# A change to a kernel

A Trainium2 kernel in raw Bass. Each change is traced through the code before it is run; then its result is given, and at the end why.

## The inputs

From the reference program:

~~~python
D_MODEL = 1024
BATCH = 1
SEQ = 1024
DEPTH = 1
GRID_W = 64
CTX_LEN = 256
N_HEADS = 8
N_KV_HEADS = 2
HEAD_DIM = 128
Q_PER_KV = N_HEADS // N_KV_HEADS
ATTN_WIDTH = N_HEADS * HEAD_DIM
KV_WIDTH = N_KV_HEADS * HEAD_DIM
WINDOW = 128
BLOCK = 128
ROPE_THETA = 10000.0
D_RNN = D_MODEL
N_LRU_BLOCKS = 16
LRU_BLOCK = D_RNN // N_LRU_BLOCKS
LRU_C = 8.0
LRU_CONV_W = 4
LRU_CONV_LEFT = 2
N_DIRS = 2
D_FF = 3 * D_MODEL
FFN_CONV_W = 3
N_MOD = 6
EPS = 1e-6
NEG_INF = -1e30
IN_SPLITS = (D_RNN, D_RNN, ATTN_WIDTH, KV_WIDTH, KV_WIDTH, D_MODEL, D_MODEL)
D_IN = sum(IN_SPLITS)
kernel_name = 'hybrid_rglru_swa_convffn_prefix_dit'
_drawn_inputs = setup_inputs
def setup_inputs(seed: int = 0) -> dict:
    key = jax.random.key(seed)
    ks = jax.random.split(key, 32)
    def nrm(k, shape, scale):
        return jax.random.normal(k, shape, jnp.float32) * scale
    u = jax.random.uniform(ks[14], (DEPTH, N_DIRS, D_RNN), jnp.float32, 0.9, 0.999)
    a0 = u ** (1.0 / LRU_C)
    return {
        'x': nrm(ks[0], (BATCH, SEQ, D_MODEL), 1.0),
        'c': nrm(ks[1], (BATCH, D_MODEL), 1.0),
        'ctx': nrm(ks[2], (BATCH, CTX_LEN, D_MODEL), 1.0),
        'c_ctx': nrm(ks[3], (D_MODEL,), 1.0),
        'w_mod': nrm(ks[4], (DEPTH, D_MODEL, N_MOD * D_MODEL), 0.5 * D_MODEL ** -0.5),
        'b_mod': nrm(ks[5], (DEPTH, N_MOD * D_MODEL), 0.02),
        'norm1_w': 1.0 + nrm(ks[6], (DEPTH, D_MODEL), 0.02),
        'w_in': nrm(ks[7], (DEPTH, D_MODEL, D_IN), D_MODEL ** -0.5),
        'lru_conv_w': nrm(ks[8], (DEPTH, LRU_CONV_W, D_RNN), LRU_CONV_W ** -0.5),
        'lru_conv_b': nrm(ks[9], (DEPTH, D_RNN), 0.02),
        'gate_a_w': nrm(ks[10], (DEPTH, N_DIRS, N_LRU_BLOCKS, LRU_BLOCK, LRU_BLOCK), LRU_BLOCK ** -0.5),
        'gate_a_b': nrm(ks[11], (DEPTH, N_DIRS, D_RNN), 0.02),
        'gate_x_w': nrm(ks[12], (DEPTH, N_DIRS, N_LRU_BLOCKS, LRU_BLOCK, LRU_BLOCK), LRU_BLOCK ** -0.5),
        'gate_x_b': nrm(ks[13], (DEPTH, N_DIRS, D_RNN), 0.02),
        'lru_lambda': jnp.log(a0) - jnp.log1p(-a0),
        'sink_logit': nrm(ks[15], (DEPTH, N_HEADS), 0.5),
        'w_o_rnn': nrm(ks[16], (DEPTH, D_RNN, D_MODEL), D_RNN ** -0.5),
        'w_o_attn': nrm(ks[17], (DEPTH, ATTN_WIDTH, D_MODEL), ATTN_WIDTH ** -0.5),
        'w_out': nrm(ks[18], (DEPTH, D_MODEL, D_MODEL), D_MODEL ** -0.5),
        'norm2_w': 1.0 + nrm(ks[19], (DEPTH, D_MODEL), 0.02),
        'w_up': nrm(ks[20], (DEPTH, D_MODEL, 2 * D_FF), D_MODEL ** -0.5),
        'ffn_conv_w': nrm(ks[21], (DEPTH, FFN_CONV_W, 2 * D_FF), FFN_CONV_W ** -0.5),
        'ffn_conv_b': nrm(ks[22], (DEPTH, 2 * D_FF), 0.02),
        'w_down': nrm(ks[23], (DEPTH, D_FF, D_MODEL), D_FF ** -0.5),
        'final_norm_w': 1.0 + nrm(ks[24], (D_MODEL,), 0.02),
    }
def setup_inputs(seed=0):
    import zlib
    import numpy as np
    out = dict(_drawn_inputs(seed))
    spreads = {}
    factors = {'ctx': 2.918,
     'norm1_w': 6.571,
     'gate_a_b': 21.744,
     'gate_x_b': 8.0,
     'sink_logit': 8.0,
     'norm2_w': 8.0,
     'ffn_conv_b': 8.0,
     'final_norm_w': 8.028}
    for name, (base, spread) in spreads.items():
        noise = np.random.default_rng([zlib.crc32(name.encode()), seed]).standard_normal(out[name].shape)
        drawn = base * np.exp(spread * noise) if base else spread * noise
        out[name] = __import__('jax').numpy.asarray(drawn.astype(out[name].dtype))
    for name, factor in factors.items():
        out[name] = (out[name] * factor).astype(out[name].dtype)
    return out
~~~

## The kernel

This version passes the check below. Parts that the changes do not touch are left out, as marked.

~~~python
import numpy as np
import concourse.bass as bass
from concourse import mybir
from contextlib import ExitStack
P = 128
D_MODEL, SEQ, CTX = 1024, 1024, 256
GRID_W, N_HEADS, HEAD_DIM, N_KV = 64, 8, 128, 2
Q_PER_KV = N_HEADS // N_KV
KV_WIDTH = N_KV * HEAD_DIM
D_FF = 3 * D_MODEL
LRU_C, N_MOD = 8.0, 6
EPS, NEG = 1e-6, -1e30
ROPE_THETA = 10000.0
KC = D_MODEL // P
XT = SEQ // P
TT = XT + CTX // P
ALL = CTX + SEQ
HALF = 512
FC = D_FF // P
KQ = KC // 2
# ... lines 21 to 55 left out
    before = np.where(k >= q, 0.0, NEG).astype(np.float32)
    after = np.where(k <= q, 0.0, NEG).astype(np.float32)
    return np.stack([before, after], 1)
def build(nc, D, out):
# ... lines 60 to 62 left out
    mult, add, sub = ALU.mult, ALU.add, ALU.subtract
    SCALE = float(HEAD_DIM) ** -0.5
    CONST = 16512
    RING = CONST + 5888
    HX = RING + 6 * 4096
    B = HX + 65536
    at = {}
    def sb(name, off, shape, dt=f32):
        at[name] = (off, off + (2 if dt == bf16 else 4) * int(np.prod(shape[1:])))
        assert at[name][1] <= 229368, name
        return nc.alloc_sbuf_tensor_at(name, shape, dt, offset=off)
# ... lines 74 to 79 left out
    ident = const("ident", [P, P])
    ones = const("ones", [P, P])
    pcol = const("pcol", [P, N_COL])
    msum = const("msum", [P, 2, 2, KC])
    mod = const("mod", [P, 2, 2, KC])
# ... lines 85 to 87 left out
    lru = const("lru", [P, 8, 2 * KC])
    decay = const("decay", [P, 2, 2 * KC])
    ss = const("ss", [P, TT])
    rms = const("rms", [P, TT])
    rstd0 = const("rstd0", [P, TT])
    sink = const("sink", [P, N_HEADS])
    nsink = const("nsink", [P, N_HEADS])
    epsc = const("epsc", [P, 1])
# ... lines 96 to 106 left out
    hx_hi = sb("hx_hi", HX, [P, KC, SEQ], f32r)
    hx_lo = sb("hx_lo", HX + 32768, [P, KC, SEQ], f32r)
    xraw = sb("xraw", HX + 32768, [P, KC, SEQ])
    xsq = sb("xsq", HX, [P, KC, SEQ])
    wmod_at = [(o, o + 4096) for o in (B, B + 8192, B + 16384, B + 24576, B + 49152, B + 57344, B + 65536, B + 73728)]
    wmod_at[3] = (B + 24576, B + 45056)
    wmod = [[sb(f"wmod{k}_{j}", wmod_at[k][j], [P, D_MODEL]) for j in range(2)] for k in range(KC)]
# ... lines 114 to 117 left out
    silu = [sb(f"silu{e}", B + 81920 + 4096 * e, [P, D_MODEL]) for e in range(2)]
    sgm = [sb(f"sgm{e}", B + 95232 + 4096 * e, [P, D_MODEL]) for e in range(2)]
    rstd_x = sb("rstd_x", B + 90112, [P, SEQ])
    rstd_c = sb("rstd_c", B + 94208, [P, CTX])
# ... lines 122 to 127 stand in the diff
    kout = [sb(f"kout{s}", B + 49152 + 8192 * s, [P, ALL]) for s in range(N_KV)]
    vx = sb("vx", B + 8192, [P, XT, KV_WIDTH])
    vctx = sb("vctx", B + 65536, [P, CTX // P, KV_WIDTH])
# ... lines 131 to 215 left out
    fnrow = sb("fnrow", HX + 32768, [P, D_MODEL])
    osq = sb("osq", HX + 36864, [P, D_MODEL])
    k_d = nc.dram_tensor("k_scratch", [N_KV, P, ALL], f32).ap()
    v_d = nc.dram_tensor("v_scratch", [P, TT, KV_WIDTH], f32).ap()
    in_rest = D["mod_rest"]
# ... lines 221 to 225 left out
    with ctx:
        acc = [ctx.enter_context(nc.psum_tensor(f"acc{s}", [P, SEQ], f32)) for s in range(2)]
        gp = ctx.enter_context(nc.psum_tensor("gp", [P, 4 * HALF], f32))
        names = """c_loaded par_loaded c_sig silu_ready lru_e lru_w consts_set sq_done x_root rstd_done xs_done
        mod_sum mod_add mod_ready hx_m_c hx_hi_c hx_lo_c hx_hi_x hx_lo_x kw_hi_s kw_ready k_full k_read c_sum c_root
        v_full v_read cx_full cx_read rc_full rc_read ctx_loaded late_loaded sq_pair row_loaded row_sig row_silu passed_act
        acc_full k_rope ksv_stored ctx_centre rest_acc rest_ready
# ... lines 233 to 251 stand in the diff
        AT = {name: count for name, (_, count) in LATER.items()}
        x_loaded = [ctx.enter_context(nc.semaphore(f"x_loaded{s}")) for s in range(KC)]
# ... lines 254 to 256 left out
        acc_read = [ctx.enter_context(nc.semaphore(f"acc_read{s}")) for s in range(2)]
# ... lines 258 to 273 left out
        def full(eng, a0, per=0, i=0):
            wait(eng, S["acc_full"], a0 + 1 + per * i)
        def slot_read(eng, a0, per=0, i=0):
            wait(eng, acc_read[a0 % 2], a0 // 2 + 1 + per // 2 * i)
# ... lines 278 to 329 left out
        def pt_bank(j):
            b = j % 3
            return acc[b // 2][:, HALF * (b % 2):HALF * (b % 2 + 1)]
        att_out = acc[1][:, HALF:SEQ]
        stat = [acc[A_ST2 % 2][:, HALF * h:HALF * (h + 1)] for h in range(2)]
        early_columns, late_columns = gp[:, HALF:HALF + 16], [gp[:, HALF * (2 + h):HALF * (2 + h) + 16] for h in range(2)]
        def block_base(n, u):
            if not isinstance(n, int) or 0 < n < XT - 1:
# ... lines 338 to 341 left out
        def _(sp):
            sp.dma_start(silu[0][:, :], D["c"].to_broadcast([P, D_MODEL])).then_inc(S["c_loaded"], 16)
            sp.dma_start(silu[1][:, :], D["c_ctx"].rearrange("(o n) -> o n", o=1).to_broadcast([P, D_MODEL])).then_inc(S["c_loaded"], 16)
            sp.dma_start(pcol[:, :], D["columns"]).then_inc(S["par_loaded"], 16)
# ... lines 346 to 351 stand in the diff
            load_mod(0)
            def load_w(src, n0, kc=KC, per=0, i=0):
# ... lines 354 to 356 left out
            w_in, w_or, w_oa, w_out, w_up = (D[n] for n in ("w_in", "w_o_rnn", "w_o_attn", "w_out", "w_up"))
            w_dn = D["w_down"]
# ... lines 359 to 366 left out
            for k in range(1, KC - 1):
                load_mod(k)
# ... lines 369 to 375 stand in the diff
                load_w(col(w_in, COL_R, n), W_RC + n)
            sp.wait_ge(S["mod_sum"], 2 * KC + 6)
            sp.dma_start(cosA[:, :], D["rope_cos"]).then_inc(S["rope_loaded"], 16)
            sp.dma_start(sinA[:, :], D["rope_sin"]).then_inc(S["rope_loaded"], 16)
            def load_gates(c, waits):
                if waits is not None:
                    wait(sp, S["g_ready"], waits)
                for b in range(2):
                    for q, name in ((0, "gate_a_w"), (2, "gate_x_w")):
                        src = D[name][0].rearrange("d n k m -> k n d m")
# ... lines 386 to 422 left out
            sp.dma_start(cosQ[:, :], D["rope_cos"]).then_inc(S["rope_loaded"], 16)
            sp.dma_start(sinQ[:, :], D["rope_sin"]).then_inc(S["rope_loaded"], 16)
            sp.dma_start(masks[:, :, :], D["masks"]).then_inc(S["late_loaded"], 16)
# ... lines 426 to 503 left out
            def up_step(e, i):
# ... lines 505 to 514 left out
                else:
                    for q in range(2):
                        sp.wait_ge(g_stored[q], GS_AT + 16 * (FC // 2 - 1))
                    for k in range(PK):
                        if k % 2 == 0:
                            sp.wait_ge(S["up_full"], AT["up_full"] + 7 * (NWP - 1) + k // 2 + 1)
# ... lines 521 to 525 left out
            sp.wait_ge(S["up_full"], AT["up_full"] + 7 * NWP)
            for m in range(4):
                sp.dma_start(x1t[m][:, :], x1_d[m]).then_inc(S["x1_loaded"], 16)
            store_row(FC - 1, 0)
            for m in range(4, KC):
                sp.dma_start(x1t[m][:, :], x1_d[m]).then_inc(S["x1_loaded"], 16)
            for q in range(PIECES):
# ... lines 533 to 548 left out
                else:
                    sp.dma_start(fnrow[:, :], D["final_norm_w"].rearrange("(o n) -> o n", o=1).to_broadcast([P, D_MODEL]))\
                        .then_inc(S["fn_loaded"], 16)
# ... lines 552 to 554 left out
            for e in range(2):
                sp.wait_ge(out_stored[e], 16 * XT // 2)
        @block.gpsimd
        def _(pool):
            def ones_of(k):
                return ones[:, :].rearrange("p (o n) -> p o n", o=1).to_broadcast([P, k, P])
            def split_w(n0, kc=KC, last_use=None, per=0, i=0):
                s = n0 % 2
                wait(pool, w_loaded[s], 16 * (n0 // 2 + 1) + 16 * (per // 2) * i)
                if last_use is not None:
                    full(pool, last_use, per, i)
# ... lines 566 to 569 left out
            nc.gpsimd.memset(ones[:, :], 1.0).then_inc(S["consts_set"], 1)
            nc.gpsimd.memset(epsc[:, :], EPS).then_inc(S["consts_set"], 1)
            def low_w(n):
# ... lines 573 to 578 stand in the diff
                pool.wait_ge(S["kw_hi_s"], s + 1)
                nc.gpsimd.tensor_tensor(kw_lo[s][:, :, :], kraw[s][:, :, :], kw_hi[s][:, :, :], sub).then_inc(S["kw_ready"], 1)
            pool.wait_ge(S["mod_sum"], 4 * KC)
# ... lines 582 to 688 left out
            def add_square(m):
                pool.wait_ge(S["sqx_done"], m + 1)
                if m == 0:
                    nc.gpsimd.tensor_scalar(ssum[:, :], sqb[:, :], 1.0, None, mult).then_inc(S["ssx_done"], 1)
                else:
                    pool.wait_ge(S["ssx_done"], m)
                    nc.gpsimd.tensor_tensor(ssum[:, :], ssum[:, :], sqb[:, :], add).then_inc(S["ssx_done"], 1)
# ... lines 696 to 703 left out
        def _(pe):
            mm = nc.tensor.matmul
# ... lines 706 to 713 left out
            def half(a0, n0, h, x_h, x_l, kc=KC, width=HALF, paced=None):
                s = n0 % 2
                o = acc[a0 % 2][:, HALF * h:HALF * h + width]
# ... lines 717 to 724 left out
            def product(a0, n0, x_h, x_l, kc=KC, per=0, i=0, paced=None):
                weights(n0, per, i)
                slot_free(a0, per, i)
# ... lines 728 to 738 stand in the diff
                    if o < 2:
                        pe.wait_ge(S["kw_ready"], o + 1)
# ... lines 741 to 750 left out
            for k in range(KC - 2):
                pe.wait_ge(S["hx_lo_x"], k + 1)
                for o in (2, 3, 0, 1):
                    first_part(k, o)
            for outs in ((2, 3), (0,), (1,)):
                for k in (KC - 2, KC - 1):
                    pe.wait_ge(S["hx_lo_x"], k + 1)
                    for o in outs:
                        first_part(k, o)
            pe.wait_ge(S["k_read"], 1)
            pe.wait_ge(S["sq_done"], KC + 1)
# ... lines 762 to 770 left out
            for j in range(XT // 2):
                if j == 1:
                    pe.wait_ge(S["k_read"], 2)
# ... lines 774 to 777 left out
                last.then_inc(S["v_full"], 1)
            pe.wait_ge(S["hx_lo_c"], 2)
# ... lines 780 to 815 left out
            def first_step():
# ... lines 817 to 823 left out
                part, s = slice(HALF, SEQ), W_S1 % 2
# ... lines 825 to 869 left out
            def branch_part(row, w_h, w_l, k, h):
                part = slice(HALF * h, HALF * (h + 1))
# ... lines 872 to 990 left out
            for ks in (range(KC - 1), range(KC - 1, KC)):
                for h in range(2):
                    part = slice(HALF * h, HALF * (h + 1))
# ... lines 994 to 1044 left out
            def fast_pair(e, i):
                w = 2 * i + e
                begin = isinstance(w, int) and w == 1
                for f, blk in enumerate((B11, T2, T3, T1, B21, T4, B22)):
# ... lines 1049 to 1063 left out
                    last.then_inc(S["up_full"], 1)
# ... lines 1065 to 1102 left out
        def _(act):
            def act_of(o, x, f, **kw):
                return nc.scalar.activation(o, x, f, **kw)
# ... lines 1106 to 1108 left out
            def high_w(n0, sem=None, value=0):
# ... lines 1110 to 1112 left out
                act_of(whi[n0 % 2][:, :, :], wst[n0 % 2][:, :, :], ACT.Copy).then_inc(S["w_hi"], 1)
            row_sigmoid(0)
            row_sigmoid(1)
            act.wait_ge(S["consts_set"], 2)
            act.wait_ge(S["lru_e"], 1)
            act_of(lru[:, 1, :], lru[:, 0, :], ACT.Exp, scale=-1.0).then_inc(S["lru_e"], 1)
# ... lines 1119 to 1131 stand in the diff
                act_of(kw_hi[s][:, :, :], kraw[s][:, :, :], ACT.Copy).then_inc(S["kw_hi_s"], 1)
            def modulated(k):
                act.wait_ge(S["xs_done"], k + 1)
# ... lines 1135 to 1140 stand in the diff
            def key_row(kh):
                act.wait_ge(S["k_full"], kh + 1)
# ... lines 1143 to 1146 left out
                act_of(kf[kh][:, :], first_out[kh], ACT.Copy).then_inc(S["k_read"], 1)
            def key_swap(kh):
                act.wait_ge(S["k_read"], kh + 1)
# ... lines 1150 to 1158 left out
            act_of(rstd_c[:, :], gp[:, 0:CTX], ACT.Sqrt, scale=1.0 / D_MODEL, bias=epsc[:, 0:1]).then_inc(S["c_root"], 1)
            def value_rows(j):
                act.wait_ge(S["v_full"], j + 1)
                act.wait_ge(S["mod_sum"], 2 * KC + 4)
                act_of(vx[:, 2 * j:2 * j + 2, :], v_bank(j).rearrange("p (t n) -> p t n", t=2), ACT.Copy).then_inc(S["v_read"], 1)
            for k in range(KC):
# ... lines 1165 to 1172 left out
                if k % KQ == KQ - 1:
                    act.wait_ge(S["hx_m_c"], k + 1)
                    act_of(hc_hi[:, k - KQ + 1:k + 1, :], craw[:, k - KQ + 1:k + 1, :], ACT.Copy).then_inc(S["hx_hi_c"], 1)
# ... lines 1176 to 1184 left out
            act_of(xc[0][:, CTX:], acc[1][:, :], ACT.Identity, scale=lcw(2, 0), bias=colat(pcol, C_LCB, 0)).then_inc(S["xc_centre"], 1)
            act.wait_ge(S["cx_full"], 1)
            act_of(vctx[:, :, :], gp[:, HALF:2 * HALF].rearrange("p (t n) -> p t n", t=2), ACT.Copy).then_inc(S["cx_read"], 1)
# ... lines 1188 to 1194 left out
            for kh in range(N_KV):
                ins = act_of(kout[kh][:, 0:CTX], gp[:, 2 * HALF + CTX * kh:2 * HALF + CTX * (kh + 1)], ACT.Copy)
            ins.then_inc(S["cx_read"], 1)
            def context_centre(c, e):
                act.wait_ge(S["rc_full"], c + 1)
                act_of(xc[e][:, 0:CTX], rc_bank, ACT.Identity, scale=lcw(2, c), bias=colat(pcol, C_LCB, c)).then_inc(S["ctx_centre"], 1)
# ... lines 1201 to 1206 left out
            def centre(c, e):
# ... lines 1208 to 1211 left out
                full(act, A_S1, 2, c)
                act.sem_inc(S["passed_act"], 1)
                act_of(xc[e][:, CTX:], acc[1][:, :], ACT.Identity, scale=lcw(2, c), bias=colat(pcol, C_LCB, c))\
                    .then_inc(S["xc_centre"], 1)
            def gate_sigmoid(c, q):
# ... lines 1217 to 1219 left out
                    act.wait_ge(S["m_done" if is_r else "b_done"], 2 * c - 1 + d)
                dst, base = (sr[d], C_GAB) if is_r else (si[d], C_GXB)
                act_of(dst[:, :], gp[:, 0:ALL], ACT.Sigmoid, bias=colat(pcol, base + KC * d, c)).then_inc(S["gate_read"], 1)
# ... lines 1223 to 1228 stand in the diff
                    act.wait_ge(S["ex_done"], 2 * c + d + 1)
                    act_of(qq[d][:, :], aa[d][:, :], ACT.Square).then_inc(S["sq2_done"], 1)
                    act_of(sr[d][:, :], sr[d][:, :], ACT.Tanh, scale=colat(decay[:, 1, :], KC * d, c)).then_inc(S["th_done"], 1)
            def roots(c):
                for d in range(2):
                    act.wait_ge(S["m_done"], 2 * c + d + 1)
                    act_of(qq[d][:, :], qq[d][:, :], ACT.Sqrt).then_inc(S["root_done"], 1)
            def gelu(c):
                full(act, A_S1 + 1, 2, c)
                dst = Y[:, c, :] if isinstance(c, int) else Y[:, ds(c, 1), :].rearrange("p o n -> p (o n)")
                act_of(dst, acc[0][:, :], ACT.Gelu_apprx_tanh).then_inc(acc_read[0], 1)
# ... lines 1240 to 1271 left out
            def high(dst, src, sem, c):
                act_of(dst[:, c, :], src[:, c, :], ACT.Copy).then_inc(S[sem], 1)
            def high_row(c):
                act_of(r_hi[c][:, :], Y[:, c, :], ACT.Copy).then_inc(S["y_hi_s"], 1)
            def merge_gate(a0, m, s, before):
# ... lines 1277 to 1279 left out
                act_of(sg[s][:, :], acc[1][:, :], ACT.Sigmoid).then_inc(acc_read[1], 1)
# ... lines 1281 to 1435 left out
            for h in range(2):
# ... lines 1437 to 1440 left out
                part = slice(HALF * h, HALF * (h + 1))
# ... lines 1442 to 1446 left out
            for h in range(2):
                for k in range(KC):
                    act.wait_ge(S["n2_a"], KC * h + k + 1)
                    act_of(x_block[(k // KQ, h)][0][:, k % KQ, :], yq[:, k, HALF * h:HALF * (h + 1)], ACT.Identity,
                           bias=rest[:, 1, k:k + 1]).then_inc(S["n2_hi"], 1)
# ... lines 1452 to 1567 left out
            for t in range(XT):
# ... lines 1569 to 1573 left out
                act_of(rms[:, t:t + 1], ss[:, t:t + 1], ACT.Sqrt, scale=1.0 / D_MODEL, bias=epsc[:, 0:1]).then_inc(S["o_rms"], 1)
        @block.vector
        def _(dve):
            v = nc.vector
            links = [0]
            def link(ins):
                links[0] += 1
                ins.then_inc(S["dve_link"], 1)
                dve.wait_ge(S["dve_link"], links[0])
# ... lines 1583 to 1586 left out
                return tile[:, c, c0:c1] if isinstance(c, int) else tile[:, ds(c, 1), c0:c1].rearrange("p o n -> p (o n)")
            dve.wait_ge(S["par_loaded"], 16 * 2)
            lam = pcol[:, C_LAM:C_LAM + 2 * KC]
# ... lines 1590 to 1609 stand in the diff
            def modulation(k, e, between=None):
                n = 2 * KC * e + 2 * k
                if e == 0:
# ... lines 1613 to 1621 left out
                bias = pcol[:, C_BMOD:C_BMOD + 2 * KC].rearrange("p (j k) -> p j k", j=2)
                v.tensor_tensor(mod[:, e, :, k:k + 1], msum[:, e, :, k:k + 1], bias[:, :, k:k + 1], add).then_inc(S["mod_add"], 1)
                dve.wait_ge(S["mod_add"], KC * e + k + 1)
                v.scalar_tensor_tensor(out=mod[:, e, 1, k:k + 1], in0=mod[:, e, 1, k:k + 1], scalar=1.0,
# ... lines 1626 to 1656 stand in the diff
                scaled(k)
            dve.wait_ge(S["silu_ready"], 2)
            modulation(0, 1, between=KC - 1)
            modulation(1, 1)
            for n in range(W_V, W_RC):
                dve.wait_ge(S["w_hi"], n + 1)
                v.tensor_tensor(wlo[n % 2][:, :, :], wst[n % 2][:, :, :], whi[n % 2][:, :, :], sub).then_inc(S["w_ready"], 1)
            for k in range(2, 5):
# ... lines 1665 to 1671 stand in the diff
                part = slice(KQ * half, KQ * (half + 1))
                dve.wait_ge(S["hx_hi_c"], half + 1)
                v.tensor_tensor(hc_lo[:, part, :], craw[:, part, :], hc_hi[:, part, :], sub).then_inc(S["hx_lo_c"], 1)
# ... lines 1675 to 1678 left out
            def taps(dst, src, n, w_at, last_sem, lk):
                for j, sh in ((0, -2), (1, -1), (3, 1)):
                    a, b = max(0, -sh), n - max(0, sh)
                    ins = v.scalar_tensor_tensor(out=dst(a, b), in0=src[:, a + sh:b + sh], scalar=w_at(j),
                                                 in1=dst(a, b), op0=mult, op1=add)
                    if j == 3:
                        ins.then_inc(last_sem, 1)
                    else:
                        lk(ins, j)
            def rotate_key(kh):
                dve.wait_ge(S["k_read"], kh + 1)
# ... lines 1690 to 1693 left out
            def add_swapped_key(kh):
# ... lines 1695 to 1698 left out
                v.tensor_tensor(kx, kx, ks[kh][:, :], add).then_inc(S["k_rope"], 1)
            def in_order(at):
                def then(ins, j):
                    ins.then_inc(S["xc_ready"], 1)
# ... lines 1703 to 1712 left out
            def split_conv(c, e):
# ... lines 1714 to 1716 left out
                dve.wait_ge(S["rc_read"], c + 1)
# ... lines 1718 to 1726 left out
            def recur(c):
                for d in range(2):
# ... lines 1729 to 1732 left out
                    whole = slice(0, ALL) if d == 0 else slice(ALL - 1, None, -1)
                    v.tensor_tensor_scan(aa[d][:, whole], aa[d][:, whole], qq[d][:, whole], 0.0, mult, add)\
                        .then_inc(S["scan_done"], 1)
                dve.wait_ge(S["scan_done"], 2 * c + 2)
                v.tensor_tensor(aa[0][:, CTX:], aa[0][:, CTX:], aa[1][:, 0:SEQ], add).then_inc(S["y_done"], 1)
# ... lines 1738 to 1742 left out
            add_swapped_key(0)
            rotate_key(1)
# ... lines 1745 to 1750 stand in the diff
                context_taps(i, e, 4 * i)
                convolve(i, e, 4 * i + 2)
# ... lines 1753 to 1775 left out
            def gated_branch(m, s, i=0):
# ... lines 1777 to 1784 left out
                v.tensor_tensor(rt[s][:, :], row, ra[s][:, :], mult).then_inc(acc_read[e], 1)
# ... lines 1786 to 1790 left out
            def rotate_queries(i, meanwhile=None):
                for s in range(2):
# ... lines 1793 to 1802 left out
                    v.tensor_tensor(yh, yh, qs[s][:, :], add).then_inc(S["q_rope"], 1)
# ... lines 1804 to 1806 left out
            dve.wait_ge(S["late_loaded"], 32)
# ... lines 1808 to 1820 left out
            def maxima(n, kh, u, h):
# ... lines 1822 to 1830 left out
                if isinstance(n, int) and n == XT - 1:
                    masked(n, kh, h, slice(256, 512), 0, limit, smax[:, kh, h:h + 1]).then_inc(S["s_max"], 1)
                    dve.wait_ge(S["s_max"], 4 * kh + h + 1)
                    masked(n, kh, h, slice(512, 768), 3, smax[:, kh, h:h + 1], low).then_inc(S["s_neg"], 1)
                elif is_edge(n):
                    masked(n, kh, h, slice(256, 768), 1, limit, low).then_inc(S["s_neg"], 1)
                else:
                    masked(n, kh, h, slice(128, 768), 0, limit, low).then_inc(S["s_neg"], 1)
            rotate_queries(KC // 2 - 1, lambda: [maxima(0, 0, 0, h) for h in range(2)])
            def sinks(n, kh, u):
                dve.wait_ge(S["s_neg"], 4 * u + 4)
                if not (isinstance(u, int) and u < 2):
                    dve.wait_ge(S["n_act"], 2 * u - 2)
                    dve.wait_ge(S["n_pool"], u - 1)
                v.tensor_tensor(esink[:, kh, :], negm[:, kh, :], sink[:, Q_PER_KV * kh:Q_PER_KV * (kh + 1)], add)\
                    .then_inc(S["s_es"], 1)
            def denominators(n, kh, u):
                dve.wait_ge(S["s_es"], 2 * u + 2)
                dve.wait_ge(S["s_exp"], 4 * u + 4)
                v.tensor_tensor(rden[:, kh, :], rsum[:, kh, :], esink[:, kh, :], add).then_inc(S["s_rden"], 1)
                dve.wait_ge(S["s_rden"], 2 * u + 1)
                v.reciprocal(rden[:, kh, :], rden[:, kh, :]).then_inc(S["s_rden"], 1)
# ... lines 1853 to 1862 left out
            def attention(n, kh, u, before):
# ... lines 1864 to 1868 left out
                maxima(n, kh, u, 2)
                if before:
# ... lines 1871 to 1880 stand in the diff
                low(y_lo, yq, y_hi, "z_hi_s", "z_lo_s", c)
            def merge(m, s, i=0):
                slot_read(dve, A_S4 + 2 * s, 4, i)
                full(dve, A_S4 + 2 * s + 1, 4, i)
                v.tensor_tensor(sg[s][:, :], acc[0][:, :], sg[s][:, :], mult).then_inc(acc_read[0], 1)
                slot_read(dve, A_S4 + 2 * s + 1, 4, i)
                dve.wait_ge(t1_loaded[s], 16 * i + 16)
                v.tensor_tensor(chunk(yq, m), sg[s][:, :], t1[s][:, :], add).then_inc(S["merged"], 1)
# ... lines 1889 to 1900 left out
            def rest_bias(a0, a1):
                bias = pcol[:, C_BMOD + 2 * KC:C_BMOD + 6 * KC].rearrange("p (a k) -> p a k", a=4)
                v.tensor_tensor(rest[:, a0:a1, :], rest[:, a0:a1, :], bias[:, a0:a1, :], add).then_inc(S["rest_ready"], 1)
# ... lines 1904 to 1932 left out
            for m in range(KC):
# ... lines 1934 to 1945 left out
                for h in range(2 if last else 1):
                    if last and h == 0:
                        dve.wait_ge(S["x1_half"], 1)
                    else:
                        full(dve, A_S5 + m)
                    part = slice(HALF * h, HALF * (h + 1)) if last else slice(0, SEQ)
                    v.scalar_tensor_tensor(out=yq[:, m, part], in0=acc[slot][:, part], scalar=rest[:, 0, m:m + 1],
                                           in1=xres[m % 2][:, part], op0=mult, op1=add)\
                        .then_inc(S["x1_part"] if last and h == 0 else acc_read[slot], 1)
            link(v.tensor_tensor(sh_diff[:, :], rest[:, 1, KQ:], rest[:, 1, 0:KQ], sub))
            def normed(h, k):
                part = slice(HALF * h, HALF * (h + 1))
                v.scalar_tensor_tensor(out=yq[:, k, part], in0=yq[:, k, part], scalar=a2col[:, k:k + 1],
                                       in1=stat[h], op0=mult, op1=mult).then_inc(S["n2_a"], 1)
            def normed_low(h, k):
                part = slice(HALF * h, HALF * (h + 1))
                x_h, x_l = x_block[(k // KQ, h)]
# ... lines 1963 to 1972 stand in the diff
                four = rstd0[:, 4 * h:4 * h + 4]
                dve.wait_ge(S["st_root"], h + 1)
                v.reciprocal(four, rms[:, 4 * h:4 * h + 4]).then_inc(S["st_rstd"], 1)
                dve.wait_ge(S["st_rstd"], AT["st_rstd"] + h + 1)
                v.tensor_tensor(diag[h][:, :, :], ident[:, :].rearrange("p (o n) -> p o n", o=1).to_broadcast([P, XT // 2, P]),
                                four.rearrange("p (t o) -> p t o", o=1).to_broadcast([P, XT // 2, P]), mult)\
                    .then_inc(S["st_diag"], 1)
            for h in range(2):
                if h == 0:
                    dve.wait_ge(S["st_spread"], AT["st_spread"] + 1)
                    full(dve, A_S5 + KC - 1)
                    dve.wait_ge(S["x1_head"], 16 * KC)
                else:
                    full(dve, A_ST2)
# ... lines 1987 to 1992 left out
            dve.wait_ge(S["n2_a"], 2 * KC)
            dve.sem_inc(acc_read[A_ST2 % 2], 1)
# ... lines 1995 to 2001 left out
            for k in range(KQ):
                dve.wait_ge(S["t_sum"], AT["t_sum"] + k + 1)
                v.scalar_tensor_tensor(out=t2f[:, k, :], in0=yq[:, k + KQ, HALF:SEQ], scalar=rest[:, 1, k + KQ:k + KQ + 1],
                                       in1=t1f[:, k, :], op0=add, op1=sub).then_inc(S["t_sum"], 1)
            plain_low(1)
            for k in range(KQ):
                dve.wait_ge(S["t_sum"], AT["t_sum"] + KQ + k + 1)
# ... lines 2009 to 2014 left out
            for k in range(KQ):
                v.scalar_tensor_tensor(out=t3f[:, k, :], in0=yq[:, k + KQ, HALF:SEQ], scalar=sh_diff[:, k:k + 1],
                                       in1=yq[:, k, HALF:SEQ], op0=add, op1=sub).then_inc(S["t_sum"], 1)
            dve.wait_ge(S["t_sum"], AT["t_sum"] + 3 * KQ)
            block_low(T2, t2f[:, :, :], 1)
            block_low(T1, t1f[:, :, :], 2)
            dve.wait_ge(S["t_sum"], AT["t_sum"] + 4 * KQ)
            block_low(T3, t3f[:, :, :], 3)
            def taps_of(p, src):
                dve.wait_ge(S["f_centre"], p + 1)
                v.scalar_tensor_tensor(out=ca[:, 1:SEQ], in0=src[:, 0:SEQ - 1], scalar=conv_col(0, 0, p),
                                       in1=ca[:, 1:SEQ], op0=mult, op1=add).then_inc(S["f_tap"], 1)
                dve.wait_ge(S["f_tap"], AT["f_tap"] + p + 1)
                v.scalar_tensor_tensor(out=ca[:, 0:SEQ - 1], in0=src[:, 1:SEQ], scalar=conv_col(2, 0, p),
                                       in1=ca[:, 0:SEQ - 1], op0=mult, op1=add).then_inc(S["f_conv"], 1)
# ... lines 2030 to 2069 left out
                v.tensor_tensor(ug[:, HALF:SEQ], up_bank[6], uu[:, 1, :], add).then_inc(S["c12_done"], 1)
# ... lines 2071 to 2077 left out
                v.tensor_tensor(uv[:, HALF:SEQ], up_bank[3], uu[:, 0, :], add).then_inc(S["c22_done"], 1)
# ... lines 2079 to 2082 left out
                v.tensor_tensor(ug[:, 0:HALF], up_bank[4], p1[:, :], add).then_inc(S["c11_done"], 1)
# ... lines 2084 to 2086 left out
                v.tensor_tensor(uv[:, 0:HALF], up_bank[5], uu[:, 0, :], add).then_inc(S["c21_done"], 1)
# ... lines 2088 to 2091 left out
                v.tensor_tensor(u2[:, :], up_bank[1], p1[:, :], add).then_inc(S["u2_done"], 1)
# ... lines 2093 to 2167 left out
def columns(a):
    cols = np.zeros((P, N_COL), np.float32)
    for at_col, name in ((C_LAM, "lru_lambda"), (C_N1, "norm1_w"), (C_BMOD, "b_mod"), (C_LCW, "lru_conv_w"), (C_LCB, "lru_conv_b"),
                         (C_GAB, "gate_a_b"), (C_GXB, "gate_x_b"), (C_N2, "norm2_w"), (C_FCB, "ffn_conv_b"), (C_FCW, "ffn_conv_w")):
        part = np.asarray(a[name], np.float32).reshape(-1, P).T
# ... lines 2173 to 2197 left out
    arrays.update(ident=np.eye(P, dtype=np.float32), masks=window_masks(), rope_cos=cos, rope_sin=sin)
# ... lines 2199 to 2203 left out
~~~

## The check

Each version is built for the chip and then run in the instruction-level simulator with its race detector on. The run must end, and the outputs must be finite and agree with the reference within bounds. A version can fail by a data race, a semaphore race, a deadlock, NaN or inf, wrong values, a read of memory that it has not written, or a refusal by the build. The simulator fills memory that was never written with NaN and refuses most reads of bytes that still belong to an earlier tile.

## Change 1, to the kernel above

~~~diff
--- before.py
+++ after.py
@@ -122,6 +122,7 @@
     kraw = [sb(f"kraw{s}", B + 73728 + 4096 * s, [P, KC, P]) for s in range(N_KV)]
     kw_hi = [sb(f"kw_hi{s}", B + 95232 + 4096 * s, [P, KC, P], f32r) for s in range(N_KV)]
     kw_lo = [sb(f"kw_lo{s}", B + 103424 + 4096 * s, [P, KC, P], f32r) for s in range(N_KV)]
+    xdiag = sb("xdiag", HX + 24576, [P, XT, P])
     junk = sb("junk", B + 111616, [P, D_MODEL])
     kf = [sb(f"kf{s}", (B + 90112, B)[s], [P, SEQ]) for s in range(N_KV)]
     ks = [sb(f"ks{s}", (B + 4096, B + 24576)[s], [P, SEQ]) for s in range(N_KV)]
@@ -233,19 +234,19 @@
         w_hi w_ready g_loaded g_zero g_hi_s g_ready xc_centre xc_ready xc_hi xc_lo gate_full
         gate_read ix_done ex_done th_done sq2_done m_done root_done b_done scan_done y_done y_hi_s y_lo_s q_cos q_sin q_rope kv_loaded rope_loaded k_hi_s k_lo_s vc_s s_full s_max s_neg
         s_exp s_es s_rden n_act n_pool n_dve mask_b passed_dve pt_full pt_hi_s pt_lo_s o_full o_read mg_hi mg_lo
-        sqx_done ssx_done st_full st_root x1_half x1_part sq_last n2_a n2_hi n2_lo
+        sqx_done ssx_done sq_columns st_root x1_half x1_part sq_last n2_a n2_hi n2_lo
         z_hi_s z_lo_s merged q_s v_s x1_head x1_last f_centre f_conv f_gelu passed_sp passed_pool dve_link kf_load ga_full ga_read""".split()
         S = {n: ctx.enter_context(nc.semaphore(n)) for n in names}
         LATER = {
             "t_sum": ("xs_done", KC + 1), "t_hi": ("hx_hi_x", KC), "t_lo": ("mod_add", KC + 8), "plain_full": ("rc_full", KC),
             "fac_hi_s": ("sq_done", KC + 1), "fac_ready": ("mod_ready", 2 * KC), "wsum_done": ("mod_sum", 4 * KC),
-            "up_full": ("v_full", 4), "p1_done": ("k_read", 2), "u2_done": ("rc_read", KC), "uu_done": ("rstd_done", 3),
-            "c22_done": ("hx_lo_c", 2), "c21_done": ("hx_lo_x", KC), "c12_done": ("silu_ready", 2), "c11_done": ("lru_w", 1),
+            "up_full": ("v_full", 4), "p1_done": ("k_read", 2), "u2_done": ("rc_read", KC), "uu_done": ("rstd_done", 4),
+            "c22_done": ("hx_lo_c", 2), "c21_done": ("hx_lo_x", KC), "c12_done": ("silu_ready", 2), "c11_done": ("lru_w", 2),
             "f_tap": ("kw_ready", 2), "dn_hi_s": ("c_sig", 2), "dn_ready": ("lru_e", 2), "dn_full": ("k_full", 2),
             "dn_added": ("x_root", 1), "f_hi_s": ("hx_m_c", KC), "f_lo_s": ("ctx_centre", KC), "v_centre": ("c_sum", 1),
             "v_tap": ("hx_hi_c", 2), "v_conv": ("v_read", 4), "f_prod": ("consts_set", 2),
             "o_T": ("cx_full", 2), "o_sq": ("c_root", 1), "o_rms": ("cx_read", 2), "o_done": ("k_rope", 6),
-            "fn_loaded": ("ctx_loaded", 16), "x1_loaded": ("late_loaded", 32), "row_copied": ("kw_hi_s", 2), "st_rstd": ("sq_pair", KC // 2),
+            "fn_loaded": ("ctx_loaded", 16), "x1_loaded": ("late_loaded", 32), "row_copied": ("kw_hi_s", 2), "st_rstd": ("sq_pair", KC - 1), "st_full": ("sq_columns", 1),
             "st_diag": ("vc_s", 2), "st_spread": ("mask_b", 2), "st_sum": ("k_lo_s", 1),
         }
         S.update({name: S[over] for name, (over, _) in LATER.items()})
@@ -346,6 +347,8 @@
             sp.dma_start(sink[:, :], D["sink_logit"].to_broadcast([P, N_HEADS])).then_inc(S["par_loaded"], 16)
             for k in range(KC):
                 sp.dma_start(xraw[:, k, :], D["x_rows"][k]).then_inc(x_loaded[k], 16)
+                if k == KQ:
+                    sp.dma_start(ident[:, :], D["ident"]).then_inc(S["late_loaded"], 16)
             def load_mod(k):
                 for j in range(2):
                     sp.dma_start(wmod[k][j][:, :], D["mod_first"][k, :, j, :]).then_inc(wm_loaded[k], 16)
@@ -369,7 +372,6 @@
             sp.dma_start(craw[:, :, :], D["ctx_rows"]).then_inc(S["ctx_loaded"], 16)
             sp.wait_ge(S["kw_ready"], N_KV)
             load_mod(KC - 1)
-            sp.dma_start(ident[:, :], D["ident"]).then_inc(S["late_loaded"], 16)
             for n in range(2):
                 load_w(col(w_in, COL_V, n), W_V + n)
             for n in range(2):
@@ -573,6 +575,7 @@
                 pool.wait_ge(S["w_hi"], n + 1)
                 nc.gpsimd.tensor_tensor(wlo[n % 2][:, :, :], wst[n % 2][:, :, :], whi[n % 2][:, :, :], sub)\
                     .then_inc(S["w_ready"], 1)
+            pool.wait_ge(S["rstd_done"], 3)
             low_w(0)
             low_w(1)
             for s in range(N_KV):
@@ -728,11 +731,14 @@
                 half(a0, n0, 0, x_h, x_l, kc, paced=paced)
                 half(a0, n0, 1, x_h, x_l, kc).then_inc(S["acc_full"], 1)
             pe.wait_ge(S["consts_set"], 2)
-            for k in range(KC // 2):
-                pe.wait_ge(S["sq_pair"], k + 1)
-                for h in range(2):
-                    last = mm(acc[0][:, HALF * h:HALF * (h + 1)], ones[:, :], xsq[:, 2 * k + 1, HALF * h:HALF * (h + 1)],
-                              start=k == 0, stop=k == KC // 2 - 1)
+            pe.wait_ge(S["sq_pair"], KC - 1)
+            for m in range(XT):
+                last = mm(acc[1][:, 2 * m:2 * m + 2], xsq[:, KC - 1, P * m:P * (m + 1)], ones[:, 0:2], start=True, stop=True)
+            last.then_inc(S["sq_columns"], 1)
+            for h in range(2):
+                pe.wait_ge(S["rstd_done"], h + 2)
+                last = mm(acc[0][:, HALF * h:HALF * (h + 1)], ones[:, :],
+                          xdiag[:, 4 * h:4 * h + 4, :].rearrange("p t n -> p (t n)"), start=True, stop=True)
             last.then_inc(S["acc_full"], 1)
             def first_part(k, o):
                 if k == 0:
@@ -1119,13 +1125,11 @@
             for k in range(KC):
                 act.wait_ge(x_loaded[k], 16)
                 act_of(xsq[:, k, :], xraw[:, k, :], ACT.Square).then_inc(S["sq_done"], 1)
-            full(act, 0)
-            for h in range(2):
-                part = slice(HALF * h, HALF * (h + 1))
-                ins = act_of(rstd_x[:, part], acc[0][:, part], ACT.Sqrt, scale=1.0 / D_MODEL, bias=epsc[:, 0:1])
-                ins.then_inc(S["x_root"] if h == 0 else acc_read[0], 1)
+            act_of(rms[:, 8:9], epsc[:, 0:1], ACT.Sqrt)
             high_w(0)
             high_w(1)
+            act.wait_ge(S["sq_columns"], 1)
+            act_of(rms[:, 0:XT], acc[1][:, 0:2 * XT:2], ACT.Sqrt, scale=1.0 / D_MODEL, bias=epsc[:, 0:1]).then_inc(S["x_root"], 1)
             for s in range(N_KV):
                 act.wait_ge(kw_loaded[s], 16)
                 act.wait_ge(S["silu_ready"], 2)
@@ -1135,6 +1139,8 @@
                 act_of(hx_hi[:, k, :], xraw[:, k, :], ACT.Identity, bias=mod[:, 0, 0, k:k + 1]).then_inc(S["hx_hi_x"], 1)
             for k in range(KC):
                 modulated(k)
+                if k == 0:
+                    act_of(rstd_x[:, :], acc[0][:, :], ACT.Copy).then_inc(acc_read[0], 1)
                 if k == 4:
                     act.wait_ge(S["ctx_loaded"], 16)
                     act_of(csq[:, :, :], craw[:, :, :], ACT.Square).then_inc(S["sq_done"], 1)
@@ -1223,6 +1229,8 @@
             def decays(c):
                 if not (isinstance(c, int) and c == 0):
                     act.wait_ge(S["y_done"], 2 * c)
+                else:
+                    act.wait_ge(S["lru_w"], 2)
                 for d in range(2):
                     act.wait_ge(S["gate_read"], 4 * c + 1 + d)
                     act_of(aa[d][:, :], sr[d][:, :], ACT.Exp, scale=colat(decay[:, 0, :], KC * d, c)).then_inc(S["ex_done"], 1)
@@ -1590,20 +1598,6 @@
             link(v.tensor_scalar(lru[:, 7, :], lam, -1.0, None, mult))
             v.tensor_tensor(lru[:, 0, :], lam, lru[:, 7, :], ALU.max).then_inc(S["lru_e"], 1)
             v.tensor_scalar(nsink[:, :], sink[:, :], -1.0, None, mult).then_inc(S["lru_w"], 1)
-            dve.wait_ge(S["lru_e"], 2)
-            link(v.tensor_scalar(lru[:, 2, :], lru[:, 1, :], 2.0, None, add))
-            link(v.reciprocal(lru[:, 3, :], lru[:, 2, :]))
-            link(v.tensor_tensor(lru[:, 2, :], lru[:, 1, :], lru[:, 3, :], mult))
-            link(v.tensor_tensor(lru[:, 3, :], lru[:, 2, :], lru[:, 2, :], mult))
-            link(v.tensor_scalar(lru[:, 4, :], lru[:, 3, :], 1.0 / 19, None, mult))
-            for o in (17, 15, 13, 11, 9, 7, 5, 3):
-                link(v.scalar_tensor_tensor(out=lru[:, 4, :], in0=lru[:, 4, :], scalar=1.0 / o, in1=lru[:, 3, :],
-                                            op0=add, op1=mult))
-            link(v.scalar_tensor_tensor(out=lru[:, 5, :], in0=lru[:, 4, :], scalar=1.0, in1=lru[:, 2, :], op0=add, op1=mult))
-            link(v.tensor_scalar(lru[:, 6, :], lru[:, 7, :], 0.0, None, ALU.max))
-            link(v.scalar_tensor_tensor(out=lru[:, 4, :], in0=lru[:, 5, :], scalar=2.0, in1=lru[:, 6, :], op0=mult, op1=add))
-            link(v.tensor_scalar(decay[:, 0, :], lru[:, 4, :], -LRU_C, None, mult))
-            link(v.tensor_scalar(decay[:, 1, :], lru[:, 4, :], LRU_C, None, mult))
             def silu_row(e):
                 dve.wait_ge(S["c_sig"], e + 1)
                 v.tensor_tensor(silu[e][:, :], silu[e][:, :], sgm[e][:, :], mult).then_inc(S["silu_ready"], 1)
@@ -1626,31 +1620,34 @@
                                        in1=pcol[:, C_N1 + k:C_N1 + k + 1], op0=add, op1=mult).then_inc(S["mod_ready"], 1)
             def scaled(k):
                 dve.wait_ge(S["mod_ready"], k + 1)
-                v.scalar_tensor_tensor(out=xraw[:, k, :], in0=xraw[:, k, :], scalar=mod[:, 0, 1, k:k + 1], in1=rstd_x[:, :],
+                if k == 0:
+                    full(dve, 0)
+                else:
+                    dve.wait_ge(acc_read[0], 1)
+                v.scalar_tensor_tensor(out=xraw[:, k, :], in0=xraw[:, k, :], scalar=mod[:, 0, 1, k:k + 1],
+                                       in1=rstd_x[:, :] if k else acc[0][:, :],
                                        op0=mult, op1=mult).then_inc(S["xs_done"], 1)
             def low_x(k):
                 dve.wait_ge(S["hx_hi_x"], k + 1)
                 v.scalar_tensor_tensor(out=hx_lo[:, k, :], in0=xraw[:, k, :], scalar=mod[:, 0, 0, k:k + 1], in1=hx_hi[:, k, :],
                                        op0=add, op1=sub).then_inc(S["hx_lo_x"], 1)
-            def pair_squares(j):
-                dve.wait_ge(S["sq_done"], 2 * j + 2)
-                v.tensor_tensor(xsq[:, 2 * j + 1, :], xsq[:, 2 * j + 1, :], xsq[:, 2 * j, :], add).then_inc(S["sq_pair"], 1)
             silu_row(0)
-            pair_squares(0)
-            pair_squares(1)
             silu_row(1)
-            pair_squares(2)
-            pair_squares(3)
+            for k in range(1, KC):
+                dve.wait_ge(S["sq_done"], k + 1)
+                if k > 1:
+                    dve.wait_ge(S["sq_pair"], k - 1)
+                v.tensor_tensor(xsq[:, k, :], xsq[:, k, :], xsq[:, k - 1, :], add).then_inc(S["sq_pair"], 1)
             dve.wait_ge(S["silu_ready"], 1)
             modulation(0, 0)
+            dve.wait_ge(S["x_root"], 1)
+            v.reciprocal(rstd0[:, 0:XT], rms[:, 0:XT]).then_inc(S["rstd_done"], 1)
+            dve.wait_ge(S["rstd_done"], 1)
+            dve.wait_ge(S["late_loaded"], 16)
             for h in range(2):
-                if h == 0:
-                    dve.wait_ge(S["x_root"], 1)
-                else:
-                    dve.wait_ge(acc_read[0], 1)
-                part = slice(HALF * h, HALF * (h + 1))
-                v.reciprocal(rstd_x[:, part], rstd_x[:, part]).then_inc(S["rstd_done"], 1)
-            dve.wait_ge(S["rstd_done"], 2)
+                v.tensor_tensor(xdiag[:, 4 * h:4 * h + 4, :], ident[:, :].rearrange("p (o n) -> p o n", o=1).to_broadcast([P, 4, P]),
+                                rstd0[:, 4 * h:4 * h + 4].rearrange("p (t o) -> p t o", o=1).to_broadcast([P, 4, P]), mult)\
+                    .then_inc(S["rstd_done"], 1)
             scaled(0)
             for k in range(1, KC):
                 modulation(k, 0, between=k - 1)
@@ -1665,7 +1662,7 @@
                 modulation(k, 1)
             dve.wait_ge(S["c_root"], 1)
             v.reciprocal(rstd_c[:, :], rstd_c[:, :]).then_inc(S["rstd_done"], 1)
-            dve.wait_ge(S["rstd_done"], 3)
+            dve.wait_ge(S["rstd_done"], 4)
             v.tensor_tensor(craw[:, :, :], craw[:, :, :], rstd_c[:, :].rearrange("p (o n) -> p o n", o=1).to_broadcast([P, KC, CTX]),
                             mult).then_inc(S["xs_done"], 1)
             def low_context(half):
@@ -1745,6 +1742,20 @@
             context_taps(0, 0, 2)
             split_conv(0, 0)
             add_swapped_key(1)
+            dve.wait_ge(S["lru_e"], 2)
+            link(v.tensor_scalar(lru[:, 2, :], lru[:, 1, :], 2.0, None, add))
+            link(v.reciprocal(lru[:, 3, :], lru[:, 2, :]))
+            link(v.tensor_tensor(lru[:, 2, :], lru[:, 1, :], lru[:, 3, :], mult))
+            link(v.tensor_tensor(lru[:, 3, :], lru[:, 2, :], lru[:, 2, :], mult))
+            link(v.tensor_scalar(lru[:, 4, :], lru[:, 3, :], 1.0 / 19, None, mult))
+            for o in (17, 15, 13, 11, 9, 7, 5, 3):
+                link(v.scalar_tensor_tensor(out=lru[:, 4, :], in0=lru[:, 4, :], scalar=1.0 / o, in1=lru[:, 3, :],
+                                            op0=add, op1=mult))
+            link(v.scalar_tensor_tensor(out=lru[:, 5, :], in0=lru[:, 4, :], scalar=1.0, in1=lru[:, 2, :], op0=add, op1=mult))
+            link(v.tensor_scalar(lru[:, 6, :], lru[:, 7, :], 0.0, None, ALU.max))
+            link(v.scalar_tensor_tensor(out=lru[:, 4, :], in0=lru[:, 5, :], scalar=2.0, in1=lru[:, 6, :], op0=mult, op1=add))
+            link(v.tensor_scalar(decay[:, 0, :], lru[:, 4, :], -LRU_C, None, mult))
+            v.tensor_scalar(decay[:, 1, :], lru[:, 4, :], LRU_C, None, mult).then_inc(S["lru_w"], 1)
             def chunk_step(i, e, j):
                 if later(i, 2):
                     recur(i - 2)
@@ -1871,10 +1882,10 @@
                     low_block(*before, 1)
                     low_block(*before, 2)
                 maxima(n, kh, u, 3)
-                sinks(n, kh, u)
                 if before:
                     low_block(*before, 3)
                     low_block(*before, 4)
+                sinks(n, kh, u)
                 denominators(n, kh, u)
             units(dve, attention, lambda n, kh, u: [low_block(n, kh, u, j) for j in range(NKB)])
             for c in range(KC):
@@ -1963,10 +1974,10 @@
                 dve.wait_ge(S["n2_hi"], KC * h + k + 1)
                 v.scalar_tensor_tensor(out=x_l[:, k % KQ, :], in0=yq[:, k, part], scalar=rest[:, 1, k:k + 1],
                                        in1=x_h[:, k % KQ, :], op0=add, op1=sub).then_inc(S["n2_lo"], 1)
-            dve.wait_ge(S["st_full"], 1)
+            dve.wait_ge(S["st_full"], AT["st_full"] + 1)
             v.tensor_copy(rstd0[:, 0:8], early_columns[:, 0:16:2]).then_inc(S["st_sum"], 1)
             for h in range(2):
-                dve.wait_ge(S["st_full"], h + 2)
+                dve.wait_ge(S["st_full"], AT["st_full"] + h + 2)
                 dve.wait_ge(S["st_sum"], AT["st_sum"] + h + 1)
                 v.tensor_tensor(rms[:, 4 * h:4 * h + 4], late_columns[h][:, 8 * h:8 * h + 8:2], rstd0[:, 4 * h:4 * h + 4], add)                    .then_inc(S["st_sum"], 1)
             for h in range(2):
~~~

### Trace

1. Hunks in order.
   - `xdiag` is new at HX+24576, [P, 8, 128] fp32, 4096 bytes.
   - In the semaphore table `st_full` becomes a later name of `sq_columns` with base 1. The bases of `uu_done` (4), `c11_done` (2) and `st_rstd` (KC-1) move.
   - The `ident` load moves up, behind `x_rows[4]`.
   - Pool waits `rstd_done` 3 before `low_w(0)`.
   - PE computes 8 column sums into `acc[1]`, then spreads `xdiag` into `acc[0]`.
   - ACT does a dummy Sqrt into `rms[:, 8:9]`, runs `high_w(0)` and `high_w(1)` earlier, and takes the roots from `acc[1]`. It copies `acc[0]` to `rstd_x` after `modulated(0)`, and `decays(0)` waits `lru_w` 2.
   - DVE has the decay chain moved later, squares summed in a chain, `xdiag` built, `scaled(0)` reading PSUM, and `rstd_done` 4 for the context.
   - In attention, `sinks` moves behind two `low_block` calls. The `st_full` waits gain their base.

2. Are the sums right? Chain: k=1 waits `sq_done` 2 and adds xsq[0] into xsq[1]. k=2 waits `sq_done` 3 and `sq_pair` 1. k=7 waits `sq_done` 8 and `sq_pair` 6. PE waits `sq_pair` 7, so xsq[7] holds all eight chunks. With xsq[7][:, 128m:128m+128] stationary and `ones[:, 0:2]` moving, column 2m of `acc[1]` holds the sum for token 128m+p on partition p. All 16 columns lie in one bank, and each matmul has `start=True`. The Trainium skill on PSUM says this clears bits, not data, so earlier columns survive because nothing accumulates. `acc[1][:, 0:16:2]` gives 8 values for `rms[:, 0:8]`. Closed.

3. Is the spread right? `xdiag[p,t,n] = ident[p,n] * rstd0[p,t]`. A matmul with `ones` gives rstd of token 128t+n on every partition. Each h covers 4*128 = 512 columns, one bank. The operands are fp32 SBUF and legal. `scaled(0)` has a single PSUM tensor input, `acc[0]`, within the limit for VectorE.

4. `xdiag` aliases xsq[6] and hx_hi[6] (6*4096 = 24576). Its writer is DVE behind `x_root`. That follows `sq_columns`, which follows `sq_pair` 7, so the last read of xsq[6] is finished. PE reads `xdiag` before `acc_full` 1. DVE waits `full(dve, 0)`, then increments `xs_done`, and ACT waits on that before any hx_hi write. The xsq[7] read by PE also lies before that point. Closed by `act.wait_ge(S["xs_done"], k + 1)`.

5. First readers and writers of the small tiles. `epsc` for the dummy Sqrt is covered by ACT's earlier `consts_set` 2. `rms[:, 8:9]` has no printed reader. The reciprocal is followed by `rstd_done` 1 before `rstd0` is used, and `late_loaded` 16 covers `ident`. That wait cannot be met by the masks: SP issues them far later, after events that descend from this DVE work.

6. Counts. `rstd_done`: reciprocal 1, diag halves 2 and 3, context 4. PE waits 2 and 3, Pool 3, context 4, and `uu_done` base is 4. `sq_pair` totals 7, base 7. `lru_w`: `nsink` 1, `decay[:, 1]` 2, base 2. `x_root` stays 1. `acc_full` 1 and `acc_read[0]` 1 keep their totals. `sq_columns` 1 and `st_full` base 1 agree with the three DVE waits printed. Any other `st_full` wait would be in lines left out.

7. Is there a cycle at the start? Pool's `low_w(0)` needs `rstd_done` 3. That needs `modulation(0, 0)` (its weights are `load_mod(0)`), `x_root` and `ident`. The old `ident` place stood behind `kw_ready`, which depends on Pool and would now close a cycle; the new place is ahead of it. `load_mod(7)` stays behind `kw_ready` 2, and the diag is finished before DVE reaches `modulation(7, 0)`. ACT's `high_w` now precedes the root and needs only weight loads 0 and 1; those SP lines are left out. No cycle shows.

8. `acc[0]` readers: DVE `scaled(0)` reads it, then ACT copies after `xs_done` 1, so the two engines never share the bank at once. `scaled(1)` waits `acc_read[0]` 1 before reading `rstd_x`. The copy writes B+90112 to B+94208; `kf[0]` shares those bytes, but its write follows on ACT behind `k_full`, which needs hx_lo_x 8, hence `scaled(7)`. Closed.

9. Next PE writes to the banks. `first_part(0, 2)` waits `hx_lo_x` 1. For `acc[1]` the ACT root read finished before `x_root`, which precedes that. For `acc[0]` the question is sharper: formerly DVE waited `acc_read[0]` before `scaled(0)`, so `hx_lo_x` 1 implied a free slot. Now `low_x(0)` probably runs inside `modulation(1, 0, between=0)`, ahead of the wait in `scaled(1)`, so `hx_lo_x` 1 does not imply that ACT's copy has finished. The guard must be a slot wait in `first_part`. The printed part shows only the `kw_ready` wait, and lines 741 to 750, where the o=2,3 case would wait, are left out. This stays open.

10. Decay chain: it reads `lru[:, 1]` after `lru_e` 2, and `lru[:, 7]` and `lru[:, 0]` stay in const space. `links[0]` is counted in the order written, and the last unlinked op feeds nothing on DVE. `decay[:, 0]` is linked before, so `lru_w` 2 covers both rows for ACT. The block waits on nothing from `decays(0)`, so no cycle forms.

11. `sinks` behind `low_block(*before, 3)` and 4: those need ACT's high parts of the earlier unit. A hang would arise only if ACT waits on `s_es` of this unit before issuing them, and ACT's order is left out. `denominators` still follows `sinks`, and nothing printed between reads `esink`.

12. Weighing: arithmetic, counts and aliases hold on the printed lines. Two places rest on hidden lines: the `acc[0]` slot wait in `first_part` (a possible race), ranked first, and the ACT order around `s_es` (a possible hang). The riskiest new access that closes in print is `xdiag` over hx_hi[6], closed by the `xs_done` wait. The forecast is a pass, with the `acc[0]` reuse as the main doubt.

Verdict before the run: it passes the check (chance of passing: 62 in 100).

### Result

The version passed the check. It also gave the right result on a Trainium2 chip.

## Why change 1 passed

A near version failed with a data race:

~~~text
PsumBankConflict: PSUM bank conflict (core 0): Activation READ(acc0) and the earlier DVE READ(acc0) both use PSUM bank 0, partitions 0-31, and nothing orders them: the earlier instruction is DVE instruction #20 and engine Activation is only synchronized with DVE instructions through #19.
[cut]
~~~

From that version to this one:

~~~diff
--- before.py
+++ after.py
@@ -1135,6 +1135,4 @@
                 act.wait_ge(S["silu_ready"], 2)
                 act_of(kw_hi[s][:, :, :], kraw[s][:, :, :], ACT.Copy).then_inc(S["kw_hi_s"], 1)
-            full(act, 0)
-            act_of(rstd_x[:, :], acc[0][:, :], ACT.Copy).then_inc(acc_read[0], 1)
             def modulated(k):
                 act.wait_ge(S["xs_done"], k + 1)
@@ -1142,4 +1140,6 @@
             for k in range(KC):
                 modulated(k)
+                if k == 0:
+                    act_of(rstd_x[:, :], acc[0][:, :], ACT.Copy).then_inc(acc_read[0], 1)
                 if k == 4:
                     act.wait_ge(S["ctx_loaded"], 16)
~~~

The easiest place to break is the spread `acc[0]`, because two engines now read it: DVE in `scaled(0)` takes `acc[0][:, :]` as `in1`, and ACT copies the same two banks into `rstd_x`. A wait on `acc_full` 1 alone, in both engines, would leave the two reads unordered with each other.

The rule is in the Trainium skill's PSUM page: two different engines may not be in one bank and quadrant at once, a read against a read included.

Here the copy follows `modulated(0)`, which begins with `act.wait_ge(S["xs_done"], k + 1)`. At k = 0 that needs `xs_done` 1, the increment of `scaled(0)` itself, so DVE's read is over before ACT's starts. In the other direction, `scaled(1)` waits `acc_read[0]` 1 before it reads `rstd_x`.

The near version had `full(act, 0)` and the copy ahead of `modulated`. Its message names "Activation READ(acc0) and the earlier DVE READ(acc0)", bank 0, with ACT synchronized with DVE only through #19. #20 is likely `scaled(0)`, the only printed DVE read of `acc[0]` at that point.

The trace in hindsight. The forecast was right. Step 8 decided it: it took the two readers of `acc[0]`, ordered them by `xs_done` 1, and ordered `scaled(1)` by `acc_read[0]` 1. Step 12 called `xdiag` the riskiest access that closes in print; the near version's failure lay in the shared read of `acc[0]`, already closed in step 8.

Steps 9 and 11 rested on left-out lines: the slot wait in `first_part`, and ACT's order around `s_es`. Step 7 also lacked the SP lines for the first weight loads. The passing run under the race detector settles these doubts: no race on the reuse of `acc[0]`, and no hang from moving `sinks`.

To carry over. When a change lets a second engine read a PSUM bank directly, check that one reader's completion orders the other reader, for example through a semaphore raised by its own instruction; a shared wait on the producing matmul does not, and two reads in one bank and quadrant collide too.
